# A change to a kernel

A Trainium2 kernel in Tile. Each change is traced through the code before it is run; then its result is given, and at the end why.

## The inputs

From the reference program:

~~~python
D_MODEL = 1024
BATCH = 1
SEQ = 2048
DEPTH = 1
N_ATTN_HEADS = 8
HEAD_DIM = 64
ATTN_WIDTH = N_ATTN_HEADS * HEAD_DIM
DILATED_PATTERNS = ((128, 1), (512, 4), (2048, 16))
SPAN = 128
MAX_DILATION = 16
PAD_MULT = MAX_DILATION * SPAN
LRU_WIDTH = D_MODEL // 2
N_LRU_BLOCKS = 8
LRU_BLOCK = LRU_WIDTH // N_LRU_BLOCKS
CONV_WIDTH = 4
LRU_C = 8.0
MIX_WIDTH = ATTN_WIDTH + LRU_WIDTH
IN_WIDTH = 3 * ATTN_WIDTH + 2 * LRU_WIDTH
D_FF = 4 * D_MODEL
NORM_EPS = 1e-6
kernel_name = "hybrid_dilated_attn_rglru_block"
_drawn_inputs = setup_inputs
def setup_inputs(seed: int = 0) -> dict:
    key = jax.random.key(seed)
    ks = jax.random.split(key, 20)
    f32 = jnp.float32
    def gain(k):
        return 1.0 + 0.05 * jax.random.normal(k, (DEPTH, D_MODEL), f32)
    u = jax.random.uniform(ks[10], (DEPTH, LRU_WIDTH), f32, 0.9, 0.999)
    a0 = u ** (1.0 / LRU_C)
    lru_lambda = jnp.log(a0) - jnp.log1p(-a0)
    return {
        "x": jax.random.normal(ks[0], (BATCH, SEQ, D_MODEL), f32),
        "mix_norm_pre": gain(ks[1]),
        "mix_norm_post": gain(ks[2]),
        "mlp_norm_pre": gain(ks[3]),
        "mlp_norm_post": gain(ks[4]),
        "w_in": jax.random.normal(ks[5], (DEPTH, D_MODEL, IN_WIDTH), f32) * D_MODEL ** -0.5,
        "conv_w": jax.random.normal(ks[6], (DEPTH, CONV_WIDTH, LRU_WIDTH), f32) * CONV_WIDTH ** -0.5,
        "conv_b": 0.01 * jax.random.normal(ks[7], (DEPTH, LRU_WIDTH), f32),
        "w_rgate": jax.random.normal(ks[8], (DEPTH, N_LRU_BLOCKS, LRU_BLOCK, LRU_BLOCK), f32) * LRU_BLOCK ** -0.5,
        "b_rgate": 0.01 * jax.random.normal(ks[9], (DEPTH, LRU_WIDTH), f32),
        "w_igate": jax.random.normal(ks[11], (DEPTH, N_LRU_BLOCKS, LRU_BLOCK, LRU_BLOCK), f32) * LRU_BLOCK ** -0.5,
        "b_igate": 0.01 * jax.random.normal(ks[12], (DEPTH, LRU_WIDTH), f32),
        "lru_lambda": lru_lambda,
        "w_out": jax.random.normal(ks[13], (DEPTH, MIX_WIDTH, D_MODEL), f32) * MIX_WIDTH ** -0.5,
        "w_ff_in": jax.random.normal(ks[14], (DEPTH, D_MODEL, D_FF), f32) * D_MODEL ** -0.5,
        "w_ff_out": jax.random.normal(ks[15], (DEPTH, D_FF, D_MODEL), f32) * D_FF ** -0.5,
    }
def setup_inputs(seed=0):
    import zlib
    import numpy as np
    out = dict(_drawn_inputs(seed))
    spreads = {}
    factors = {'b_rgate': 30.511, 'b_igate': 23.993}
    for name, (base, spread) in spreads.items():
        noise = np.random.default_rng([zlib.crc32(name.encode()), seed]).standard_normal(out[name].shape)
        drawn = base * np.exp(spread * noise) if base else spread * noise
        out[name] = __import__('jax').numpy.asarray(drawn.astype(out[name].dtype))
    for name, factor in factors.items():
        out[name] = (out[name] * factor).astype(out[name].dtype)
    return out
~~~

## The kernel

This version passes the check below. Parts that the changes do not touch are left out, as marked.

~~~python
import collections
import contextlib
import numpy as np
import concourse.bass as bass
import concourse.tile as tile
from concourse import mybir
F32 = mybir.dt.float32
F32R = mybir.dt.float32r
AF = mybir.ActivationFunctionType
ALU = mybir.AluOpType
PSUM = bass.MemoryType.PSUM
DRAM = bass.MemoryType.DRAM
P = 128
S = 2048
D = 1024
KT = D // P
TB = 512
NTB = S // TB
HD = 64
NP = 4
NQ = S // P
DFF = 4096
HT = 1024
FT = DFF // P
FC = 2
NC = 4
MR = P // NC
NBH = HT // TB
NQH = HT // P
SQ2PI = 0.7978845608028654
EPS = 1e-6
NEG = -1.0e30
def f32(ap):
    return ap.bitcast(F32)
# ... lines 35 to 38 left out
def split(nc, hi, lo, src, lo_eng=None):
    return (nc.scalar.copy(out=hi, in_=src),
            (lo_eng or nc.vector).tensor_tensor(out=lo, in0=src, in1=f32(hi), op=ALU.subtract))
def rsqrt_mean(nc, pool, ss, k, name, eps, e=None):
    v = e or nc.vector
    ms = pool.tile([P, k], F32, tag="rs_ms", bufs=2, name=f"ms_{name}")
    sd = pool.tile([P, k], F32, tag="rs_sd", bufs=2, name=f"sd_{name}")
    r0 = pool.tile([P, k], F32, tag="rs_r0", bufs=2, name=f"r0_{name}")
    t = pool.tile([P, k], F32, tag="rs_t", bufs=2, name=f"t_{name}")
    r = pool.tile([P, k], F32, tag="rs_r", bufs=4, name=f"r_{name}")
    nc.scalar.activation(out=sd, in_=ss, func=AF.Sqrt, scale=1.0 / D, bias=eps)
    v.tensor_scalar(out=ms, in0=ss, scalar1=-0.5 / D, scalar2=-0.5 * EPS, op0=ALU.mult, op1=ALU.add)
    nc.vector.reciprocal(out=r0, in_=sd)
    if k == 1 and e is None:
        v.scalar_tensor_tensor(out=t, in0=r0, scalar=ms, in1=r0, op0=ALU.mult, op1=ALU.mult)
    else:
        v.tensor_tensor(out=t, in0=r0, in1=ms, op=ALU.mult)
        v.tensor_tensor(out=t, in0=t, in1=r0, op=ALU.mult)
    if e is None:
        v.scalar_tensor_tensor(out=r, in0=t, scalar=1.5, in1=r0, op0=ALU.add, op1=ALU.mult)
    else:
        v.tensor_scalar(out=t, in0=t, scalar1=1.5, scalar2=None, op0=ALU.add)
        v.tensor_tensor(out=r, in0=t, in1=r0, op=ALU.mult)
    return r
# ... lines 63 to 65 left out
class Project:
    def __init__(self, tc, p, pa, pl, bank, cst, scr, x, xT, g1, w_in):
        self.tc, self.nc, self.p, self.pa, self.bank, self.cst, self.scr = tc, tc.nc, p, pa, bank, cst, scr
        self.x, self.xT, self.w_in, self.pl, self.norm, self.ahead = x, xT, w_in, pl, {}, {}
        self.h, self.bc, self.lo = [None] * NBH, [None] * NBH, tc.nc.gpsimd
# ... lines 71 to 73 left out
        self.ahead[hf, ct] = self.load_w(hf, ct)
    def load_w(self, hf, ct, lo_eng=None, px=None):
        if (hf, ct) in self.ahead:
            return self.ahead.pop((hf, ct))
        nc, p = self.nc, px or self.p
        hi = p.tile([P, KT, P], F32R, tag="wH", bufs=4 if px else 2, name=f"wH{hf}_{ct}")
        lo = p.tile([P, KT, P], F32R, tag="wL", bufs=4 if px else 2, name=f"wL{hf}_{ct}")
# ... lines 81 to 88 left out
        hi = p.tile([P, KT, P], F32R, tag="wH", bufs=4, name=f"wH0_{ct}")
        lo = p.tile([P, KT, P], F32R, tag="wL", bufs=4, name=f"wL0_{ct}")
        raws = [p.tile([P, KT // 2, P], F32, tag="wraw", bufs=6, name=f"wraw0_{ct}_{i}") for i in range(2)]
        jobs = list(START)
# ... lines 93 to 100 left out
    def load_norm(self, tb, px=None):
        nc, p = self.nc, self.p
        n = TB // P
        parts = 1 if px else 2
        w = D // parts
        ss = p.tile([P, 2, n], F32, tag="ss", bufs=2, name=f"ss{tb}")
# ... lines 107 to 117 left out
    def load_x(self, tb, px=None, also=None):
# ... lines 119 to 151 left out
        nc.scalar.copy(out=bcast, in_=pbc)
        self.bc[tb % NBH] = bcast
    def product(self, hf, ct, w, b, tag="P"):
        hi, lo = w
        pe = self.nc.tensor
        z = self.bank(tag, f"z{hf}_{ct}_{b}")
        for k in range(KT):
            hh, hl = self.h[b][k]
            pe.matmul(z, hi[:, k, :], hh, start=(k == 0), stop=False)
            pe.matmul(z, hi[:, k, :], hl, start=False, stop=False)
            pe.matmul(z, lo[:, k, :], hh, start=False, stop=(k == KT - 1))
        return z
    def qkv(self, hf, pr):
        nc, p, scr = self.nc, self.p, self.scr
        v, pe = nc.vector, nc.tensor
        last = hf == 0 and pr == NP - 1
# ... lines 168 to 223 left out
        v.reciprocal(out=q, in_=q)
# ... lines 225 to 242 left out
    def recurrent(self, hf, cs, w=None, px=None):
# ... lines 244 to 247 left out
    def recurrent_block(self, hf, c, b, wx, wg, px):
# ... lines 249 to 263 left out
        pr = self.bank("X", f"pr{n}")
# ... lines 265 to 296 left out
def attention(tc, p, bank, cst, scr, hf, mask_a_d, mask_b_d, pj, pw=None, px=None):
# ... lines 298 to 301 left out
    NX = 2 * (hf + 1)
    mask_a = p.tile([P, 2 * P], F32, tag="mask_a", name=f"mask_a{hf}")
    nc.sync.dma_start(out=mask_a, in_=mask_a_d)
    mask_b = p.tile([P, NX * P], F32, tag="mask_b", name=f"mask_b{hf}")
    nc.sync.dma_start(out=mask_b, in_=mask_b_d[:, (4 - NX) * P:])
    def runs(t):
        return t.rearrange("p (i c n m) -> p i n c m", c=NC, n=4, m=MR)
    def transpose_split(blocks, dst_h, dst_l, name):
        t = bank("pT", f"pT{hf}_{name}")
        for i, blk in enumerate(blocks):
            pe.transpose(t[:, i * P:(i + 1) * P], blk, ident)
        split(nc, dst_h, dst_l, t[:, 0:len(blocks) * P])
    def across(t, i):
        a = t[:, (i - 1) * TB + 3 * MR:(i + 1) * TB]
        return bass.AP(a.tensor, a.offset, [list(a.ap[0]), [3 * P + MR, 2], [P, NC], [1, MR]])
    def twice(t):
        row, *rest = [list(x) for x in t.ap]
        return bass.AP(t.tensor, t.offset, [row, [0, 2], *rest])
    def probs(part, n):
        tags, bufs, n = (("thA", "tlA"), 1, n) if part == "A" else (("thB", "tlB"), 2, n)
        return [p.tile([P, (8 if hf else n) * P], F32R, tag=t, bufs=bufs, name=f"{t}{hf}") for t in tags]
    def fold(dst, o, pat, **kw):
        t = p.tile([HD, TB], F32, tag="fold", bufs=1, name="fold")
        s.copy(out=t, in_=o[HD:P, :])
        v.tensor_tensor(out=dst, in0=o[0:HD, :].rearrange(pat, **kw), in1=t.rearrange(pat, **kw), op=ALU.add)
    def softmax_rows(st, u, cols, sp, sm, parts, mask, name):
        neg = p.tile([P, len(parts)], F32, tag="neg", bufs=4, name=f"neg{name}")
        for j, (c0, w) in enumerate(parts):
            v.tensor_tensor_reduce(out=sm[:, c0:c0 + w], in0=sp[:, c0:c0 + w], in1=mask[:, mask.shape[-1] - w:],
                                   scale=1.0, scalar=-3.0e38, op0=ALU.add, op1=ALU.max,
                                   accum_out=st[:, 0, u, cols[j]:cols[j] + 1])
        if len(parts) == 2 and cols[1] != cols[0] + 1:
            mx = st[:, 0, u, cols[0]:cols[1] + 1:cols[1] - cols[0]]
# ... lines 335 to 343 stand in the diff
        qs = pw.tile([P, HT], F32R, tag="w", bufs=WB, name=f"qs{n_}") if hf else p.tile([P, HT], F32R, tag="qs", bufs=2, name=f"qs{n_}")
        if px:
            kh, kl = [px.tile([P, NK], F32R, tag="r", bufs=4, name=f"k{x}{n_}") for x in "hl"]
        else:
            kh, kl = [p.tile([P, NK], F32R, tag=f"k{x}", bufs=2, name=f"k{x}{n_}") for x in "hl"]
        vb = p.tile([P, NX * NC, P], F32R, tag="vb", bufs=1 + hf, name=f"vb{n_}")
# ... lines 350 to 357 stand in the diff
                nc.sync.dma_start(out=f32(t[:, x * HT:(x + 1) * HT]), in_=f32(twice(scr["k"][x][pr][u, a])))
            yield
# ... lines 360 to 370 stand in the diff
        for c in range(NC):
            cs = slice(c * MR, (c + 1) * MR)
            for i in range(NBH):
# ... lines 374 to 396 stand in the diff
            n_ = f"{hf}_{2 * pr + u}"
            row = slice(u * HD, (u + 1) * HD)
            ud = slice(u * P, (u + 1) * P)
            get, loc = head(u), {}
            def scores(b2):
                qs, kh, kl, vb, qa = get()
                ka = runs(kh), runs(kl)
                n0 = 4 * b + 2 * b2
                sp = bank("S", f"S{n_}_{n0}")
                sm = p.tile([P, TB], F32, tag="sm", bufs=SMB[hf], name=f"sm{n_}_{n0}")
                parts = []
                for j in range(2):
                    n = hf * NQH + n0 + j
                    q = qa[:, (n0 + j) * P:(n0 + j + 1) * P]
                    i, r = divmod(n, 4)
                    w = (2 if n else 1) * P
                    c0 = 2 * P * (j + 1) - w
                    parts.append((c0, w))
                    dst = sp[:, c0:c0 + w].rearrange("p (n c m) -> p n c m", c=NC, m=MR)
                    for x, t in enumerate((kh, kl)):
                        if r:
                            keys = ka[x][:, i, r - 1:r + 1]
                        elif n:
                            keys = across(t, i)
# ... lines 421 to 428 stand in the diff
                th, tl = loc["p"]
                sm, s0 = loc[b2]
                ts = slice(4 * b2 * P + s0, 4 * (b2 + 1) * P)
                transpose_split([sm[:, i:i + P] for i in range(s0, TB, P)], th[:, ts], tl[:, ts], f"{n_}_{b}_{b2}")
            def values():
                th, tl = loc["p"]
                o = bank("o", f"oA{n_}_{b}")
                keys = [(4 * b + j, (2 * j + 1) * P, min(2 * j + 3, 8) * P) for j in (0, 2, 1, 3)]
                keys.insert(2, (4 * b - 1, 0, P))
                keys = [k for k in keys if k[0] + hf >= 0]
                for i, (kb, c0, c1) in enumerate(keys):
                    j = c0 // (2 * P)
                    dst = o[:, j * P:j * P + c1 - c0]
                    for x in (th, tl):
                        pe.matmul(dst, env["va"][:, kb + hf, ud], x[:, c0:c1], start=(i == 0 and x is th),
                                  stop=(i == len(keys) - 1 and x is tl))
                fold(runs(env["na"])[row, b], o, "p (n c m) -> p n c m", c=NC, m=MR)
            return [lambda i=i: scores(i) for i in range(2)], [lambda i=i: turn(i) for i in range(2)], values
        held = {}
        def part_b(u, c):
            n_ = f"{hf}_{2 * pr + u}"
# ... lines 450 to 456 left out
            sms, parts = {}, []
            def scores(i):
                qs, kh, kl, vb, qa = get()
                kx = [t.rearrange("p (x c m) -> p c x m", c=NC, m=P) for t in (kh, kl)]
                w = (2 * hf + i + 1) * P
                if i == 0 or hf:
                    loc["s"] = (bank("S", f"SB{n_}_{c}_{i}"),
                                p.tile([P, TB], F32, tag="sm", bufs=SMB[hf], name=f"smB{n_}_{c}_{i}"))
                    parts.clear()
                sp, sm = loc["s"]
                c0 = sum(x[1] for x in parts)
                parts.append((c0, w))
                sms[i] = (sm, c0)
                q = qs[:, (i * NC + c) * P:(i * NC + c + 1) * P]
                dst = sp[:, c0:c0 + w].rearrange("p (x m) -> p x m", m=P)
                pe.matmul(dst, q, kx[0][:, c, 0:w // P], start=True, stop=False)
# ... lines 473 to 479 stand in the diff
                th, tl = loc["p"]
                ts = slice(first[k], first[k] + len(groups[k]) * P)
                transpose_split([sms[i][0][:, sms[i][1] + x * P:sms[i][1] + (x + 1) * P] for x, i in groups[k]],
                                th[:, ts], tl[:, ts], f"B{n_}_{c}_{k}")
            def values():
                th, tl = loc["p"]
                vb = get()[3]
                if c % 2 == 0:
                    held["o"] = bank("o", f"oB{n_}_{c}")
                o = held["o"]
                for x in range(NX):
                    at = [k for k, t in enumerate(slots) if t[0] == x]
                    cols = slice(at[0] * P, (at[-1] + 1) * P)
                    step = at[-1] - at[0] if len(at) == 2 else 1
                    dst = o[:, (c % 2 + 1) * 2 * P - len(at) * P:(c % 2 + 1) * 2 * P]
                    for t in (th, tl):
                        pe.matmul(dst.rearrange("p (i m) -> p i m", m=P), vb[:, x * NC + c, :],
                                  t[:, cols].rearrange("p (i m) -> p i m", m=P)[:, ::step], start=(x == 0 and t is th),
                                  stop=(x == NX - 1 and t is tl))
                if c % 2:
                    dst = env["nb"].rearrange("p (i c m) -> p c i m", c=NC, m=P)[row, c - 1:c + 1]
                    fold(dst, o, "p (c i m) -> p c i m", c=2, m=P)
            return [lambda i=i: scores(i) for i in range(2)], [lambda k=k: turn(k) for k in range(len(groups))], values
        todo = []
# ... lines 504 to 510 stand in the diff
        dma = (g if hf else nc.sync).dma_start
        pst = bank("o", f"pst{hf}_{pr}")
        for k in range(2):
            sa = pj.tile([P, 4, 4, NC], F32, tag="sa", bufs=2, name=f"sa{hf}_{pr}_{k}")
            v.tensor_tensor(
                out=sa, in1=cst["sel"][:, 0:NC].unsqueeze(1).unsqueeze(1).to_broadcast([P, 4, 4, NC]), op=ALU.mult,
                in0=st["A"][:, k].rearrange("p u (i n) -> p n (u i)", n=4).unsqueeze(3).to_broadcast([P, 4, 4, NC]))
            for n in range(4):
# ... lines 519 to 524 stand in the diff
        v.tensor_copy(out=dd, in_=mA)
        v.tensor_tensor(out=gm, in0=mB, in1=dd, op=ALU.max)
        v.tensor_tensor(out=eA, in0=dd, in1=gm, op=ALU.subtract)
# ... lines 528 to 533 stand in the diff
        v.reciprocal(out=dd, in_=dd)
        v.tensor_tensor(out=eA, in0=eA, in1=dd, op=ALU.mult)
        v.tensor_tensor(out=eB, in0=eB, in1=dd, op=ALU.mult)
# ... lines 537 to 542 stand in the diff
            for i in range(2):
                for u in range(2):
                    dma(out=co[i][u * HD:(u + 1) * HD, :],
                        in_=scr["co"][hf][pr][i, u:u + 1, cs].partition_broadcast(HD))
            g.tensor_tensor(out=na[:, cs], in0=na[:, cs], in1=co[0], op=ALU.mult)
            g.tensor_tensor(out=nb[:, cs], in0=nb[:, cs], in1=co[1], op=ALU.mult)
            g.tensor_tensor(out=na[:, cs], in0=na[:, cs], in1=nb[:, cs], op=ALU.add)
            nc.gpsimd.dma_start(out=scr["mix"][hf][pr][:, cs], in_=na[:, cs])
    def pair(pr):
        todo, ending, _ = units(pr)
        for scores, turn, values in todo:
            if len(turn) == 2:
                for f, t in zip(scores, turn):
                    f()
                    t()
            else:
# ... lines 559 to 565 stand in the diff
RB = 4
GB = 6
SB = 4
BANKS = {"P": 2, "X": 1, "B": 2, "T": 2, "O": 1}
RINGS = {"A": "PPX", "C": "TTO"}
class Shared:
    def __init__(self, pg, bank):
        self.pg, self.bank = pg, bank
    def r(self, name, shape=(P, 4, TB)):
        return self.px.tile(list(shape), F32, tag="r", bufs=RB, name=name)
    def w(self, name, shape=(P, D)):
        return self.px.tile(list(shape), F32, tag="w", bufs=WB, name=name)
    def pair(self, name, shape):
        return [self.pg.tile(list(shape), F32R, tag=f"f{x}", bufs=GB, name=f"{name}{x}") for x in "HL"]
    def s(self, name, shape, dt=F32):
        return self.pg.tile(list(shape), dt, tag="s", bufs=SB, name=name)
def split_there(nc, hi, lo, lo_eng=None):
    split(nc, hi, lo, f32(lo), lo_eng)
def load_w_out(tc, p, w_out, hf, order, cst, between):
    nc = tc.nc
    wo = {}
    for k in reversed(order):
        wo[k] = [p.tile([P, D], F32R, tag=f"wo{x}{k}", name=f"wo{x}{hf}_{k}") for x in "HL"]
    for k in order:
        hi, lo = wo[k]
        between()
        with tc.issue_after(cst["load"].ins) if hf else contextlib.nullcontext():
            nc.sync.dma_start(out=f32(lo), in_=w_out[k])
        for i in range(2):
            ds = slice(i * TB, (i + 1) * TB)
            split_there(nc, hi[:, ds], lo[:, ds])
    return wo
class Norm:
    def __init__(self, nc, p, name, bufs=4):
        self.nc, self.st = nc, p.tile([P, 7], F32, tag="nm", bufs=bufs, name=f"nm_{name}")
        self.first, self.second = self.st[:, 0:1], self.st[:, 1:2]
    def half(self):
        e, st = self.nc.vector, self.st
        e.tensor_scalar(out=st[:, 2:3], in0=self.first, scalar1=1.0 / D, scalar2=EPS, op0=ALU.mult, op1=ALU.add)
        e.tensor_scalar(out=st[:, 3:4], in0=st[:, 2:3], scalar1=-0.5, scalar2=None, op0=ALU.mult)
    def full(self):
        v, st = self.nc.vector, self.st
        ss, c, h, r = self.second, st[:, 4:5], st[:, 5:6], st[:, 6:7]
        self.root = self.nc.scalar.activation(out=c, in_=ss, func=AF.Sqrt, scale=1.0 / D, bias=st[:, 2:3])
        v.tensor_scalar(out=h, in0=ss, scalar1=-0.5 / D, scalar2=st[:, 3:4], op0=ALU.mult, op1=ALU.add)
        v.reciprocal(out=c, in_=c)
# ... lines 612 to 614 left out
def mix_columns(nc, sh, scr, hf, order, t):
    mx = {}
    for g0 in range(0, KT, 4):
        n = f"{hf}_{t}_{g0}"
        hi, lo = sh.pair(f"m{n}", (P, 4, P))
# ... lines 620 to 625 left out
class OutProj:
    def __init__(self, tc, sh, p, scr, hf, wo, order, x, g2, g3):
        self.nc, self.sh, self.p, self.scr, self.hf, self.wo, self.order, self.x = tc.nc, sh, p, scr, hf, wo, order, x
        self.ahead = self.load(0)
# ... lines 630 to 634 left out
    def product(self, t, i, mx):
        pe, order = self.nc.tensor, self.order
        o = self.sh.bank("AC"[i], f"m{self.hf}_{t}_{i}")
        ds = slice(i * TB, (i + 1) * TB)
        for k in order:
            (mh, ml), (wh, wl) = mx[k], self.wo[k]
            pe.matmul(o, mh, wh[:, ds], start=(k == order[0]), stop=False)
            pe.matmul(o, mh, wl[:, ds], start=False, stop=False)
            pe.matmul(o, ml, wh[:, ds], start=False, stop=(k == order[-1]))
        return o
    def load(self, t):
        tt = self.hf * NQH + t
        xt = self.sh.w(f"xt{tt}")
        self.nc.sync.dma_start(out=xt, in_=self.x[tt * P:(tt + 1) * P, :])
        return xt
    def finish(self, t, m):
        nc, sh = self.nc, self.sh
        v, s = nc.vector, nc.scalar
        tt = self.hf * NQH + t
        n1, n2 = Norm(nc, self.p, f"m{tt}"), Norm(nc, self.p, f"x{tt}")
        half = [slice(i * TB, (i + 1) * TB) for i in range(2)]
        xt = self.ahead
        if t < NQH - 1:
            self.ahead = self.load(t + 1)
        x2 = sh.w(f"x2_{tt}")
        s.activation(out=x2[:, half[0]], in_=m[0], func=AF.Square, accum_out=n1.first)
        n1.half()
        last = s.activation(out=x2[:, half[1]], in_=m[1], func=AF.Square, accum_out=n1.second)
        self.squared = last
        r = n1.full()
        for i, ds in enumerate(half):
            v.scalar_tensor_tensor(out=x2[:, ds], in0=m[i], scalar=r, in1=self.gb[0][i], op0=ALU.mult, op1=ALU.mult)
            v.tensor_tensor(out=x2[:, ds], in0=x2[:, ds], in1=xt[:, ds], op=ALU.add)
            s.activation(out=xt[:, ds], in_=x2[:, ds], func=AF.Square, accum_out=(n2.second if i else n2.first))
            if i == 0:
                n2.half()
        self.stored = nc.gpsimd.dma_start(out=self.scr["x2"][tt], in_=x2)
        r = n2.full()
        self.rooted = n2.root
        for i, ds in enumerate(half):
            self.scaled = v.scalar_tensor_tensor(out=xt[:, ds], in0=x2[:, ds], scalar=r, in1=self.gb[1][i], op0=ALU.mult,
                                                 op1=ALU.mult)
        return xt
LEFT = {1: "A11", 2: "A12", 3: "S4", 4: "A22", 5: "S1", 6: "S2", 7: "S3"}
RIGHT = {1: "B11", 2: "B21", 3: "B22", 4: "T4", 5: "T1", 6: "T2", 7: "T3"}
# ... lines 680 to 689 left out
class Factors:
    EARLY, LATE = ("B11", "B21", "T3"), ("T2", "T4", "T1", "B22")
    def __init__(self, nc, sh, hf, pH):
        self.nc, self.sh, self.hf, self.H = nc, sh, hf, {}
# ... lines 694 to 725 left out
        (b11, t3), (b21, _) = self.R
        e.tensor_tensor(out=b11[:, :, cs], in0=t3[:, :, cs], in1=b11[:, :, cs], op=ALU.add)
        e.tensor_tensor(out=b21[:, :, cs], in0=b21[:, :, cs], in1=b11[:, :, cs], op=ALU.subtract)
    def late(self, b):
        (t2, _), (t4, b22) = self.R
        v = self.nc.vector
        for c in range(TB // P):
# ... lines 733 to 737 left out
            made = self.split(b, {"T2": t2, "T4": t4, "T1": t2, "B22": b22}[b], cs)
# ... lines 739 to 742 left out
def mlp_in(tc, sh, scr, hf, H, w1, w2, place):
    nc = tc.nc
    v, s, g, pe = nc.vector, nc.scalar, nc.gpsimd, nc.tensor
    def pair(j):
# ... lines 747 to 749 left out
        def load(f):
            if hf and j < 2:
                return None, None
            t = place[j] if f == 0 and j < 2 else sh.w(f"w1r{n}_{f}", (P, KT, P))
            nc.sync.dma_start(out=t, in_=w1[2 * j + f])
            return t[:, 0:KH], t[:, KH:KT]
# ... lines 756 to 765 left out
        def product(o, m, start):
            hi, lo = f[m]
            bh, bl = H[RIGHT[m]]
            for k in range(KH):
                pe.matmul(o, hi[:, k], bh[:, k], start=start and k == 0, stop=False, skip_group_check=True)
                pe.matmul(o, hi[:, k], bl[:, k], start=False, stop=False, skip_group_check=True)
                pe.matmul(o, lo[:, k], bh[:, k], start=False, stop=k == KH - 1, skip_group_check=True)
# ... lines 773 to 775 left out
        def add(t, o):
# ... lines 777 to 805 left out
        s.copy(out=z11, in_=a)
# ... lines 807 to 810 left out
        s.copy(out=z12, in_=a)
# ... lines 812 to 814 left out
        s.copy(out=z22, in_=a)
# ... lines 816 to 827 left out
        A = sh.r(f"as{n}")
# ... lines 829 to 831 left out
        g.dma_start(out=scr["a"][hf][j][:, 3:7], in_=A)
        if hf == 0 and j in (5, 9):
            w2_sums(v)
        yield
    def w2_sums(e):
        j = todo.pop(0)
# ... lines 838 to 841 left out
    todo = list(range(NJ))
    return [pair(j) for j in range(NJ)]
def mlp_in_rest(pairs):
    for j in range(0, NJ, 2):
        both = pairs[j:j + 2]
        for i in TURNS[min(j // 2, 2)]:
            next(both[i])
        if j == NJ - 2:
            yield
        for x in both:
            next(x)
TURNS = [(0, 0, 1, 1), (1, 1, 0, 0, 1, 1, 0, 1, 0, 0, 1, 1), (0, 0, 1, 1, 0, 0, 1, 1, 0, 1, 0, 0, 1, 1)]
def mlp_out(tc, sh, p, cst, scr, hf, w2, g4, out):
    nc = tc.nc
    v, s, g, pe = nc.vector, nc.scalar, nc.gpsimd, nc.tensor
    n4 = TB // P
    y = []
    plain = {1: 0, 2: 1, 3: 2}
    order = ORDER2[hf]
# ... lines 861 to 866 stand in the diff
        for x, src in (("a", scr["a"][hf][j][:, SCR[m]]),
                       ("b", scr["w2"][j][:, plain[m]] if m in plain else scr["b"][j][:, SCR_B[m]])):
            if at < GB // 2:
                hi, lo = sh.pair(f"{x}{n}", (P, TB))
            elif at < (GB + SB // 2) // 2:
                hi, lo = [sh.s(f"{x}{n}{y}", (P, TB), F32R) for y in "HL"]
            else:
# ... lines 874 to 881 stand in the diff
        ts = slice(t * P, (t + 1) * P)
        pe.matmul(o, ah[:, ts], bh, start=fresh and j == 0, stop=False, skip_group_check=True)
        pe.matmul(o, ah[:, ts], bl, start=False, stop=False, skip_group_check=True)
        pe.matmul(o, al[:, ts], bh, start=False, stop=j == NJ - 1, skip_group_check=True)
    def take(m, t, o):
        lo, hi = y[t], y[n4 + t]
        dst = {1: lo[:, left], 2: lo[:, left], 6: hi[:, left], 4: hi[:, left], 7: hi[:, right], 5: hi[:, right],
               3: lo[:, right]}[m]
        if m in (2, 4, 5 if hf else 7):
            v.tensor_tensor(out=dst, in0=o, in1=dst, op=ALU.add)
        else:
            s.copy(out=dst, in_=o)
    def gains():
        g4b.append(p.tile([P, D], F32, tag="g4b", name=f"g4b{hf}"))
        with tc.issue_after(cst["load"].ins):
            nc.sync.dma_start(out=g4b[0], in_=g4.partition_broadcast(P))
    def load_x2(tt):
        x2 = sh.w(f"x2e{tt}")
        with tc.issue_after(cst["load"].ins):
            nc.sync.dma_start(out=x2, in_=scr["x2"][tt])
# ... lines 902 to 919 stand in the diff
                nc.sync.dma_start(out=out[tt // NC, tt % NC][:, ds], in_=y[t][:, ds])
    def finish_left(t):
        tt = hf * NQH + t
        st = Norm(nc, p, f"y{tt}")
        x2 = load_x2(tt)
        sumsq(nc, p, st.first, y[t][:, left], f"y{tt}_0")
        st.half()
        g.tensor_tensor(out=y[t][:, left], in0=y[t][:, left], in1=g4b[0][:, left], op=ALU.mult)
        return st, x2
    def finish_right(t, o, st, x2):
        tt = hf * NQH + t
        sumsq(nc, p, st.second, o, f"y{tt}_1")
        v.tensor_tensor(out=y[t][:, right], in0=o, in1=g4b[0][:, right], op=ALU.mult)
        r = st.full()
# ... lines 934 to 951 stand in the diff
        for j in range(NJ):
            f = ahead.pop(0) if ahead else factors(m, j)
            if last and j >= NJ // 2:
                fs.append(f)
                continue
            for t in range(n4):
# ... lines 958 to 971 stand in the diff
                    product(o[t], t, j, fs[j - NJ // 2], fresh)
                    yield
                finish_right(t, o[t], *ends[t])
# ... lines 975 to 987 stand in the diff
        todo += [[*x, None] for x in parts]
        todo[-1][-1] = ending
        loads += load
    n = len(todo) // len(loads)
    for _ in range(4):
        fill(FIRSTFILL // 4)
# ... lines 994 to 1001 stand in the diff
            loads[0](False)
            if k % n == 3:
# ... lines 1004 to 1019 stand in the diff
ORDER2 = (1, 6, 5, 3, 2, 7, 4), (1, 2, 6, 7, 5, 4, 3)
START = ((0, 0, 2), (1, 2, 4), (3, 4, 8))
def trunk(tc, x, xT, g1, g2, g3, g4, w_in, conv_w, conv_b, w_r, b_r, w_i, b_i, lam, w_out, w1, w2,
          ident_d, sel_d, mask_a, mask_b, out):
    nc = tc.nc
    out = out[0].rearrange("(b m c) d -> b c m d", m=P, c=NC)
    def sb(name, side):
        return tc.tile_pool(name=name, bufs=1, side=side, reuse_waits="tile")
    def pp(name, side):
        return tc.tile_pool(name=name, bufs=1, side=side, space=PSUM, reuse_waits="tile")
    order = [4, 5, 6, 7, 0, 1, 2, 3]
    with (
        tc.tile_pool(name="cst", bufs=1, side="left") as c,
        tc.tile_pool(name="scr", bufs=1, space=DRAM) as d,
    ):
        cst = {}
        cst["ident"] = c.tile([P, P], F32, name="ident")
        nc.gpsimd.dma_start(out=cst["ident"], in_=ident_d)
        cst["sel"] = c.tile([P, NC + MR], F32, name="sel")
# ... lines 1039 to 1041 left out
        cst["eps"] = c.tile([P, 1], F32, name="eps")
        eps = c.tile([P, 1], F32, name="eps0")
        nc.vector.memset(eps, EPS)
        nc.scalar.activation(out=cst["eps"], in_=eps, func=AF.Identity)
# ... lines 1046 to 1048 left out
        scr = {
# ... lines 1050 to 1054 left out
            "x2": [d.tile([P, D], F32, name=f"sx2{i}") for i in range(S // P)],
# ... lines 1056 to 1062 left out
        banks = per.enter_context(pp("banks", "left"))
        turn = collections.Counter()
        def bank(tag, name):
            if tag in RINGS:
                turn[tag] += 1
                tag = RINGS[tag][turn[tag] % 3 - 1]
            return banks.tile([P, TB], F32, tag=tag, bufs=BANKS[tag], name=name)
        wst = contextlib.ExitStack()
        def load_wo(hf, between=lambda: None):
            return load_w_out(tc, wst.enter_context(sb(f"wo{hf}", "right")), scr["wout"], hf, order, cst, between)
        with contextlib.ExitStack() as st:
# ... lines 1074 to 1118 left out
            place = {"S": ("B", "B"), "pT": ("T", "T"), "o": ("O", "T")}
# ... lines 1120 to 1130 left out
        sh.px = per.enter_context(sb("px", "left"))
        def half(hf, wo, mx):
            with contextlib.ExitStack() as st:
                F = Factors(nc, sh, hf, st.enter_context(sb(f"hA{hf}", "left")))
                h2 = {}
                po = st.enter_context(sb(f"op{hf}", "left"))
                with contextlib.nullcontext():
                    place = [po.tile([P, 4, TB], F32, name="place1")] if hf else [
# ... lines 1139 to 1142 left out
                    for t in range(NQH):
# ... lines 1144 to 1148 left out
                        if t < NQH - 2:
                            with tc.issue_after(op.squared.ins):
                                mx.append(mix_columns(nc, sh, scr, hf, order, t + 2))
                    wst.close()
                    F.tiles(st.enter_context(sb(f"hB{hf}", "right")), F.LATE)
                    pairs = mlp_in(tc, sh, scr, hf, F.H, w1, w2, place)
                    next(pairs[0])
                    columns(NQH - 2)
                    for j in (0, 1, 1, 2):
                        next(pairs[j])
                    columns(NQH - 1)
                    for j in (2, 0):
                        next(pairs[j])
                    made = F.done
                    for step in (1, "T2", 0, "T4", 1, "T1", 0, 1, "B22"):
                        with tc.issue_after(made[0].ins), tc.issue_after(made[1].ins):
                            if step in F.LATE:
                                made = F.late(step)
                            else:
                                next(pairs[step])
                                made = made if hf else sh.made
                end = mlp_in_rest(pairs)
                next(end)
            return end
        def run_all(steps):
            for _ in steps:
                pass
        with per, tc.manual_schedule(engines={mybir.EngineType.PE}):
            end = half(0, wo, ready)
            with sb("y0", "left") as p:
                rest = mlp_out(tc, sh, p, cst, scr, 0, w2, g4, out)
# ... lines 1180 to 1187 stand in the diff
                    ready = [mix_columns(nc, sh, scr, 1, order, t) for t in range(2)]
            end = half(1, wo, ready)
            with sb("y1", "left") as p:
                rest = mlp_out(tc, sh, p, cst, scr, 1, w2, g4, out)
                next(rest)
                run_all(end)
                run_all(rest)
FIRST = 0
SH = 2
ORDER = "q00 r02 q01 a0 r03 q02 a1 q03 x2 x3 a2 q10 a3"
BETWEEN = "r10 r11 r12 r13"
LATER = "q11 q12 q13"
def _by_residue(t):
    return t.reshape(NTB, P, NC, -1).transpose(0, 2, 1, 3).reshape(t.shape)
def _constants():
    run = np.arange(P).reshape(MR, NC).T.reshape(-1)
    dist = run[:, None] + P - np.concatenate([run, run + P])[None, :]
    mask_a = np.where((dist >= 0) & (dist <= P), 0.0, NEG).astype(np.float32)
    dist = np.arange(P)[:, None] + 3 * P - np.arange(4 * P)[None, :]
    mult = ((dist >= 0) & (dist <= P)) * 1 + ((dist >= 0) & (dist % 4 == 0))
    mask_b = np.where(mult > 0, np.log(np.maximum(mult, 1)), NEG).astype(np.float32)
    i = np.arange(P)[:, None]
    sel = np.concatenate([i // MR == np.arange(NC), i % MR == np.arange(MR)], axis=1).astype(np.float32)
    return np.eye(P, dtype=np.float32), sel, mask_a, mask_b
def _layout(inp):
# ... lines 1213 to 1215 left out
    ident, sel, mask_a, mask_b = _constants()
# ... lines 1217 to 1229 left out
def kernel(**inputs):
# ... lines 1231 to 1234 left out
    for i, a in enumerate(_layout(inputs)):
        a = np.ascontiguousarray(a)
        arrays[f"in_{i}_dram"] = a
        args.append(nc.dram_tensor(f"in_{i}_dram", a.shape, mybir.dt.from_np(a.dtype), kind="ExternalInput").ap())
# ... lines 1239 to 1243 left out
~~~

## The check

Each version is built for the chip and then run in the instruction-level simulator with its race detector on. The run must end, and the outputs must be finite and agree with the reference within bounds. A version can fail by a data race, a semaphore race, a deadlock, NaN or inf, wrong values, a read of memory that it has not written, or a refusal by the build. The simulator fills memory that was never written with NaN and refuses most reads of bytes that still belong to an earlier tile. Tile gives a tile its slot at its first write; tiles of one tag take their slots in the order in which the code first writes them, while other ready work may be reordered; a deadlock over slots is found when the kernel is built. The race detector takes semaphore waits and drains, with what follows from them, as order. Queue order serves between TensorE's matmuls and transposes, except in the row-tile case below; on another engine it does not order a compute instruction's write after an earlier compute instruction's read, whatever the distance. It also counts as data races, when nothing orders them, two engines on one PSUM bank and 32-partition quadrant, reads included; two matmuls from different row tiles of one tiling mode into one bank and quadrant; and two Pool instructions in which different Q7 cores both read or both write the same 16 partitions, the cores being counted from each operand's start partition. A wait on an engine's compute instruction covers its earlier compute instructions. Most reads of SBUF or PSUM bytes last written under another tensor's name are refused, padding included.

## Change 1, to the kernel above

~~~diff
--- before.py
+++ after.py
@@ -335,9 +335,13 @@
         else:
             mx = st[:, 0, u, cols[0]:cols[0] + len(parts)]
         v.tensor_scalar(out=neg, in0=mx, scalar1=-1.0, scalar2=None, op0=ALU.mult)
-        for j, (c0, w) in enumerate(parts):
-            s.activation(out=sm[:, c0:c0 + w], in_=sm[:, c0:c0 + w], func=AF.Exp, bias=neg[:, j:j + 1],
-                         accum_out=st[:, 1, u, cols[j]:cols[j] + 1])
+        def exps(parts=list(parts)):
+            for j, (c0, w) in enumerate(parts):
+                s.activation(out=sm[:, c0:c0 + w], in_=sm[:, c0:c0 + w], func=AF.Exp, bias=neg[:, j:j + 1],
+                             accum_out=st[:, 1, u, cols[j]:cols[j] + 1])
+        if hf:
+            return exps
+        exps()
     def head_loads(pr, u):
         n_ = f"{hf}_{2 * pr + u}"
         ud = slice(u * P, (u + 1) * P)
@@ -350,8 +354,11 @@
         qa = (pw or p).tile([P, HT], F32R, tag="w" if hf else "qa", bufs=WB if hf else 1, name=f"qa{n_}")
         yield qs, kh, kl, vb, qa
         nc.sync.dma_start(out=f32(qs), in_=f32(scr["q"][hf][pr][u].rearrange("a c t -> c a t")))
-        for i in range(NBH):
-            v.tensor_copy(out=qa[:, i * TB:(i + 1) * TB].rearrange("p (n c m) -> p n c m", c=NC, m=MR), in_=runs(qs)[:, i])
+        def by_runs():
+            for i in range(NBH):
+                v.tensor_copy(out=qa[:, i * TB:(i + 1) * TB].rearrange("p (n c m) -> p n c m", c=NC, m=MR), in_=runs(qs)[:, i])
+        if not hf:
+            by_runs()
         yield
         for a, t in ((0, kh), (1, kl)):
             for x in range(hf + 1):
@@ -360,11 +367,16 @@
         for x in range(hf + 1):
             nc.sync.dma_start(out=f32(vb[:, x * NQH:(x + 1) * NQH, :]),
                               in_=f32(scr["v"][x][pr].rearrange("(g p) d -> p g d", p=P)[:, :, ud]))
+        if hf:
+            by_runs()
     def pair_loads(pr):
         n_ = f"{hf}_{pr}"
         st = {k: pj.tile([P, 2, 2, NQH], F32, tag=f"st{k}", bufs=2, name=f"st{k}{n_}") for k in "AB"}
         na = pj.tile([P, HT], F32, tag="na", bufs=1 + hf, name=f"na{n_}")
         nb = pj.tile([P, HT], F32, tag="nb", bufs=1 + hf, name=f"nb{n_}")
+        return st, na, nb
+    def values_a(pr):
+        n_ = f"{hf}_{pr}"
         va = p.tile([P, NQH + hf, 2 * P], F32R, tag="va", bufs=1, name=f"va{n_}")
         if hf:
             nc.sync.dma_start(out=f32(va[:, 0, :]), in_=f32(scr["v"][0][pr][TB:HT, :].rearrange("(c n m) d -> c m n d", c=NC, m=MR)[:, :, 3]))
@@ -374,23 +386,26 @@
                 t0 = i * TB + c * P
                 (g if hf else nc.sync).dma_start(out=f32(va[cs, hf + 4 * i:hf + 4 * i + 4, :]),
                                                  in_=f32(scr["v"][hf][pr][t0:t0 + P, :].rearrange("(n m) d -> m n d", m=MR)))
-        return st, na, nb, va
+        return va
     def units(pr):
         env = {}
         def pair_env():
             if not env:
-                env["st"], env["na"], env["nb"], env["va"] = pair_loads(pr)
+                env["st"], env["na"], env["nb"] = pair_loads(pr)
+                if not hf:
+                    env["va"] = values_a(pr)
         def head(u):
             def get(rest=True):
                 pair_env()
                 if u not in env:
                     env["l", u] = head_loads(pr, u)
                     env[u] = next(env["l", u])
-                behind = tc.issue_after(cst["load"].ins) if hf else contextlib.nullcontext()
-                with behind:
-                    for _ in env["l", u]:
-                        if not rest:
-                            break
+                for _ in env["l", u]:
+                    if not rest:
+                        break
+                else:
+                    if "va" not in env:
+                        env["va"] = values_a(pr)
                 return env[u]
             return get
         def part_a(u, b):
@@ -421,8 +436,8 @@
                         else:
                             keys = ka[x][:, 0, 0:1]
                         pe.matmul(dst, q, keys, start=(x == 0), stop=(x == 1))
-                softmax_rows(env["st"]["A"], u, (n0, n0 + 1), sp, sm, parts, mask_a, f"{n_}_{n0}")
                 loc[b2] = sm, parts[0][0]
+                return softmax_rows(env["st"]["A"], u, (n0, n0 + 1), sp, sm, parts, mask_a, f"{n_}_{n0}")
             def turn(b2):
                 if "p" not in loc:
                     loc["p"] = probs("A", 8)
@@ -473,7 +488,7 @@
                 pe.matmul(dst, q, kx[1][:, c, 0:w // P], start=False, stop=True)
                 if i or hf:
                     cols = [(i + 1 - len(parts) + j) * NC + c for j in range(len(parts))]
-                    softmax_rows(env["st"]["B"], u, cols, sp, sm, parts, mask_b, f"B{n_}_{c}_{i}")
+                    return softmax_rows(env["st"]["B"], u, cols, sp, sm, parts, mask_b, f"B{n_}_{c}_{i}")
             def turn(k):
                 if "p" not in loc:
                     loc["p"] = probs("B", 7 if hf else 3)
@@ -504,7 +519,7 @@
         for u in range(2):
             todo += [part_a(u, b) for b in range(NBH)] + [part_b(u, c) for c in range(NC)]
         def ending():
-            join(pr, env["st"], env["na"], env["nb"])
+            return join(pr, env["st"], env["na"], env["nb"])
         return todo, ending, [head(u) for u in range(2)]
     def join(pr, st, na, nb):
         R = 2 * NQH
@@ -519,6 +534,7 @@
                 pe.matmul(pst[0:R, k * P + n * MR:k * P + (n + 1) * MR], sa[:, n].rearrange("p a c -> p (a c)"), cst["sel"][:, NC:],
                           start=True, stop=True)
             pe.transpose(pst[0:R, (2 + k) * P:(3 + k) * P], st["B"][:, k].rearrange("p u n -> p (u n)"), ident)
+        yield
         mA, dA, mB, dB = [pst[0:R, i * P:(i + 1) * P] for i in range(4)]
         jt = pj.tile([P, TB], F32, tag="jt", bufs=1, name=f"jt{hf}_{pr}")
         gm, eA, eB, dd = [jt[0:R, i * P:(i + 1) * P] for i in range(4)]
@@ -528,6 +544,7 @@
         v.tensor_tensor(out=eB, in0=mB, in1=gm, op=ALU.subtract)
         s.activation(out=eA, in_=eA, func=AF.Exp)
         s.activation(out=eB, in_=eB, func=AF.Exp)
+        yield
         v.tensor_tensor(out=dd, in0=dA, in1=eA, op=ALU.mult)
         v.tensor_tensor(out=gm, in0=dB, in1=eB, op=ALU.mult)
         v.tensor_tensor(out=dd, in0=dd, in1=gm, op=ALU.add)
@@ -537,6 +554,7 @@
         for i, e in enumerate((eA, eB)):
             dma(out=scr["co"][hf][pr][i].rearrange("h (n j) -> (h n) j", j=P), in_=e)
         for b in range(NBH):
+            yield
             cs = slice(b * TB, (b + 1) * TB)
             cc = (pw or p).tile([P, 2, TB], F32, tag="w" if hf else "co", bufs=WB if hf else 1, name=f"co{hf}_{pr}_{b}")
             co = [cc[:, i] for i in range(2)]
@@ -559,7 +577,8 @@
                 for f in scores + turn:
                     f()
             values()
-        ending()
+        for _ in ending():
+            pass
     return units if hf else pair
 SMB = (3, 4)
 WB = 5
@@ -861,6 +880,11 @@
     m_at = {m: i for i, m in enumerate(order)}
     left, right = slice(0, TB), slice(TB, D)
     def factors(m, j):
+        parts = load(m, j)
+        for hi, lo in parts:
+            split_there(nc, hi, lo)
+        return [*parts[0], *parts[1]]
+    def load(m, j):
         n = f"{hf}_{m}_{j}"
         at = j if hf else (m_at[m] * NJ + j) % 4
         parts = []
@@ -874,8 +898,7 @@
                 hi, lo = [p.tile([P, TB], F32R, tag="e", bufs=4 * NJ - 2 * GB - SB, name=f"{x}{n}{y}") for y in "HL"]
             with tc.issue_after(cst["load"].ins) if "load" in cst else contextlib.nullcontext():
                 cst["load"] = nc.sync.dma_start(out=f32(lo), in_=src)
-            split_there(nc, hi, lo)
-            parts += [hi, lo]
+            parts.append((hi, lo))
         return parts
     def product(o, t, j, fs, fresh):
         ah, al, bh, bl = fs
@@ -902,18 +925,24 @@
         return x2
     def finish(t):
         tt = hf * NQH + t
-        ss = p.tile([P, 1], F32, tag="ssy", bufs=2, name=f"ssy{tt}")
+        ss, c, h, r = [p.tile([P, 1], F32, tag=f"ss{k}", bufs=2, name=f"ss{k}{tt}") for k in range(4)]
         sumsq(nc, p, ss, y[t], f"y{tt}")
+        v.tensor_scalar(out=h, in0=ss, scalar1=-0.5 / D, scalar2=-0.5 * EPS, op0=ALU.mult, op1=ALU.add)
+        if hf:
+            x2 = load_x2(tt)
+            for ds in (left, right):
+                g.tensor_tensor(out=y[t][:, ds], in0=y[t][:, ds], in1=g4b[0][:, ds], op=ALU.mult)
+        yield
+        s.activation(out=c, in_=ss, func=AF.Sqrt, scale=1.0 / D, bias=cst["eps"])
+        yield
+        v.reciprocal(out=c, in_=c)
+        v.scalar_tensor_tensor(out=h, in0=c, scalar=h, in1=c, op0=ALU.mult, op1=ALU.mult)
+        v.scalar_tensor_tensor(out=r, in0=h, scalar=1.5, in1=c, op0=ALU.add, op1=ALU.mult)
         if hf == 0:
-            r = rsqrt_mean(nc, p, ss, 1, f"y{tt}", cst["eps"])
             v.scalar_tensor_tensor(out=y[t], in0=y[t], scalar=r, in1=g4b[0], op0=ALU.mult, op1=ALU.mult)
             g.dma_start(out=y[t], in_=scr["x2"][tt], accum_op=ALU.add)
             g.dma_start(out=out[tt // NC, tt % NC], in_=y[t])
             return
-        x2 = load_x2(tt)
-        for ds in (left, right):
-            g.tensor_tensor(out=y[t][:, ds], in0=y[t][:, ds], in1=g4b[0][:, ds], op=ALU.mult)
-        r = rsqrt_mean(nc, p, ss, 1, f"y{tt}", cst["eps"])
         for ds in (left, right):
             v.scalar_tensor_tensor(out=y[t][:, ds], in0=y[t][:, ds], scalar=r, in1=x2[:, ds], op0=ALU.mult, op1=ALU.add)
             with tc.issue_after(cst["load"].ins):
@@ -934,18 +963,57 @@
         for ds in (left, right):
             v.scalar_tensor_tensor(out=y[t][:, ds], in0=y[t][:, ds], scalar=r, in1=x2[:, ds], op0=ALU.mult, op1=ALU.add)
             nc.sync.dma_start(out=out[tt // NC, tt % NC][:, ds], in_=y[t][:, ds])
+    g4b, banks = [], {}
+    if hf == 0:
+        sets = [(m, j) for m in order for j in range(NJ)]
+        made, jobs = {}, []
+        def part(i, x, k):
+            hi, lo = made[i][x]
+            if k == 0:
+                s.copy(out=hi, in_=f32(lo))
+            else:
+                v.tensor_tensor(out=lo, in0=f32(lo), in1=f32(hi), op=ALU.subtract)
+        for i in range(3):
+            made[i] = load(*sets[i])
+        for k in range(4):
+            part(0, k // 2, k % 2)
+        yield
+        y += [p.tile([P, D], F32, tag=f"y{t}", name=f"y{hf}_{t}") for t in range(NQH)]
+        for i, (m, j) in enumerate(sets):
+            if j == 0:
+                if m in (1, 2, 7):
+                    o = [sh.bank(x, f"o{hf}_{m}_{t}") for t, x in enumerate("AOAA")]
+                if m == 2:
+                    gains()
+            if i + 3 < len(sets):
+                made[i + 3] = load(*sets[i + 3])
+            (ah, al), (bh, bl) = made.pop(i)
+            for t in range(n4):
+                product(o[t], t, j, (ah, al, bh, bl), m in (1, 2, 7))
+                if i + 1 < len(sets):
+                    part(i + 1, t // 2, t % 2)
+                if j == NJ - 1:
+                    take(m, t, o[t])
+                    if m in (2, 4):
+                        jobs.append(finish(t if m == 2 else n4 + t))
+                if jobs and next(jobs[0], True):
+                    jobs.pop(0)
+                yield
+        for job in jobs:
+            for _ in job:
+                pass
+        return
     ahead = [factors(order[0], j) for j in range(3)]
     yield
-    g4b, banks = [], {}
     for m, then in zip(order, (*order[1:], None)):
         fresh = m in (1, 2, 7)
         if fresh:
-            o = [sh.bank(x, f"o{hf}_{m}_{t}") for t, x in enumerate("AOAA" if m == 1 or hf == 0 else "BBTT")]
+            o = [sh.bank(x, f"o{hf}_{m}_{t}") for t, x in enumerate("AOAA" if m == 1 else "BBTT")]
             banks.update({k: o for k in {1: (1, 6, 5, 3), 2: (2,), 7: (7, 4)}[m]})
         o = banks[m]
         if m == 2:
             gains()
-        last = hf == 1 and m == order[-1]
+        last = m == order[-1]
         if last:
             ends = [finish_left(t) for t in range(n4)]
         fs = []
@@ -958,14 +1026,11 @@
                 product(o[t], t, j, f, fresh)
                 yield
         if then:
-            ahead = [factors(then, j) for j in range(NJ if hf and then == order[-1] else 3)]
+            ahead = [factors(then, j) for j in range(NJ if then == order[-1] else 3)]
         if not y:
-            if hf:
-                for i in range(4):
-                    y2 = sh.r(f"y{hf}_{i}").rearrange("p a d -> p (a d)")
-                    y += [y2[:, :D], y2[:, D:]]
-            else:
-                y += [p.tile([P, D], F32, tag=f"y{t}", name=f"y{hf}_{t}") for t in range(NQH)]
+            for i in range(4):
+                y2 = sh.r(f"y{hf}_{i}").rearrange("p a d -> p (a d)")
+                y += [y2[:, :D], y2[:, D:]]
         for t in range(n4):
             if last:
                 for j in range(NJ // 2, NJ):
@@ -975,13 +1040,17 @@
                 continue
             take(m, t, o[t])
             if m == 4:
-                finish(n4 + t)
-            elif m == 2 and hf == 0:
-                finish(t)
+                for _ in finish(n4 + t):
+                    pass
 def interleave(units, rest):
-    def fill(n):
-        for _ in range(n):
+    ends = []
+    def fill(n, then=None):
+        for i in range(n):
             next(rest, None)
+            if i == 0 and then:
+                then()
+        if ends and next(ends[0], True):
+            ends.pop(0)
     todo, loads = [], []
     for pr in range(NP):
         parts, ending, load = units(pr)
@@ -994,8 +1063,7 @@
         loads[0](False)
     loads.pop(0)
     for f in todo[0][0]:
-        f()
-        fill(2)
+        fill(2, f())
     for k, (_, turn, values, ending) in enumerate(todo):
         ahead = todo[k + 1][0] if k + 1 < len(todo) else [lambda: None] * 2
         if k % n < 4 and loads:
@@ -1004,16 +1072,15 @@
                 loads.pop(0)
         turn[0]()
         fill(2)
-        ahead[0]()
-        fill(2)
+        fill(2, ahead[0]())
         turn[1]()
         fill(2)
-        ahead[1]()
-        fill(1 if k + n >= len(todo) else 2 - k % 2)
+        fill(1 if k + n >= len(todo) else 2 - k % 2, ahead[1]())
         values()
         if ending:
-            fill(2)
-            ending()
+            ends.append(ending())
+    while ends:
+        fill(1)
 FIRSTFILL = 32
 NJ = FT // 2
 KH = KT // 2
@@ -1180,8 +1247,9 @@
                 next(rest)
                 run_all(end)
                 with sb("at1", "right") as pa:
-                    interleave(attention(tc, pa, lambda k, n: bank(place[k][1], n), cst, scr, 1, mask_a, mask_b, p,
-                                         sh.px, sh.px), rest)
+                    with tc.manual_schedule(engines={mybir.EngineType.Activation, mybir.EngineType.DVE, mybir.EngineType.SP}):
+                        interleave(attention(tc, pa, lambda k, n: bank(place[k][1], n), cst, scr, 1, mask_a, mask_b, p,
+                                             sh.px, sh.px), rest)
                 wo = load_wo(1, lambda: [next(rest, None) for _ in range(4)])
                 run_all(rest)
                 with tc.issue_after(cst["load"].ins):
~~~

### Trace

1. Hunks in order.
- softmax_rows: the Exp loop becomes `exps`, returned unissued for hf=1; touches `sm`, `neg` (bufs 4), `st`.
- head_loads: the `qa` copies (`by_runs`) move behind the k and `vb` loads for hf=1; `qa` and `qs` share tag "w" (WB=5).
- pair_loads/values_a: `va` (bufs 1) gets its own function.
- units/get: `issue_after` is dropped; for hf=1 `va` loads once a head's loads are exhausted.
- both `scores` return `exps`; `ending` returns `join`, now a generator with yields; `pair` drains it.
- mlp_out: `load` is separated from `factors`; `finish` becomes a generator with tags ss0..ss3; new hf=0 pipeline `made`/`part`/`jobs`; the old loop serves hf=1 only.
- interleave: `fill(n, then)` issues `then` after one product and advances `ends[0]` once per call.
- trunk: interleave runs under `manual_schedule` for Activation, DVE and SP; PE is already under it.

2. Deferred Exp. `parts=list(parts)` is copied at definition, so `parts.clear()` in part_b's next `scores` does not reach it. `fill(2, ahead[0]())` issues the Exp at i==0, before `turn` of that unit. On the last trips `1 if k + n >= len(todo)` or `2 - k % 2` is at least 1, so i==0 always occurs. For the final k, `lambda: None` gives `then=None`. One `neg` is pending at a time against 4 slots. Closed.

3. `qa` and `va` before their first read. `scores` calls `get()` with rest=True, which exhausts head_loads, so `by_runs` is traced before the matmul on `qa`. The `else` then sets `env["va"]` before any `values()`. The yields after creation are: qs, kh, kl. The fourth `get(False)` runs `vb`, `by_runs`, and ends the loop without break. With n = 24/4... recount: todo has 4 pairs × 2 heads × 6 = 48 units and loads has 8, so n=6. `k % n < 4` gives four calls, the last at k%6==3. Each head is complete before its scores.

4. `va` with one slot. Pair pr+1's head 0 finishes loading at k=12pr+9. Pair pr's `va` readers are part_a `values` at k=12pr+0,1,6,7, traced earlier on PE. The write waits on earlier work only. `vb` has 2 slots: head h+1's load follows head h-1's last read, traced a head earlier.

5. hf=0 pipeline, slots. NJ=16, 7×16=112 sets. `at = (m_at*16 + j) % 4 = i % 4`. at 0..2 take `sh.pair` (fH/fL, 6 slots each, two tiles per set); at 3 takes tag "s" (4 slots, four tiles per set). `(GB + SB//2)//2 = 4`, so tag "e" is unused for hf=0. Among any four consecutive sets i..i+3, three use f (6 slots) and one uses s. Load i+3 reuses the slots of set i-1, whose products are traced already. i=0: load 3 into s. i=1: load 4 reuses set 0. i=109..111: no load, and `part` stops at i+1=112. Exactly full, with no overrun. Whether `mlp_in` still holds f/s tiles when sets 0..2 load sits in left-out lines. Those three early loads match the old `ahead` of three, with fewer H slots taken now.

6. Split order. `part(i+1, t//2, t%2)` gives a-hi, a-lo, b-hi, b-lo across t=0..3, all before set i+1's products. The instructions equal `split` with `src=f32(lo)`. fH tiles are first written in set order.

7. PSUM and `take`. Order for hf=0 is 1,6,5,3,2,7,4. `o` is renewed at m=1,2,7, so 6,5,3 accumulate on m=1's banks, 2 stands alone, and 4 follows 7. This equals the old `banks` map. "AOAA" yields P,O,P,X. `take(m,t,o[t])` follows product j=15 of the same t. The next write to that bank comes four products later and waits on the take. ACT's takes wait only on products traced earlier.

8. `jobs`. A bare `yield` returns None, so `next(job, True)` is falsy until exhaustion: three calls per job, one call per product. For m=2, job 0 starts at t=0, right after its take. y[t] left comes from m=1,2 and right from m=3, both done. Four jobs finish in 12 products. Jobs run serially, so ss tags with bufs 2 suffice. For m=4, y[4+t] left (6,4) and right (5,7) are complete, and the trailing loop drains leftovers. `gains()` at m=2, j=0 precedes its first use.

9. `finish` arithmetic. h=-ms/2, c=1/sqrt(ms), h=c·h·c, r=(h+1.5)·c, as in `rsqrt_mean`. `scalar=h` with `out=h` is one [P,1] element per partition within one instruction. All operands start at partition 0. Tag names ss0..ss3 are new in pools y0/y1.

10. `join` as a generator: PSUM tag of `pst`. The call maps `bank(place[k][1], n)` with `"o": ("O","T")` and `"pT": ("T","T")`, so `pst`, `oA`, `oB` and every `pT` share tag T with 2 slots. `ending()` is appended after `values()` of k=11. `pst` is written at the end of the next `fill`, after `turn[0]` of k=12 (pT#1). Trace: pT#1, fill [stage 1: `pst` written], scores, fill [stage 2: mA, mB read], `turn[1]` (pT#2), fill [stage 3: dA, dB read], fill, `values` (oA). While `pst` holds one slot, pT#2 needs pT#1's slot, freed by its split, traced earlier. oA comes after stage 3. k=12 is a part_a unit, so `held["o"]` is not live. No cycle on T.

11. Tag "w" under fixed queue order. The `cc` stages run at the fourth fill of k=12 and the first of k=13. Live "w" tiles then: `qs`, `qa` of the current head (2), the next head's `qs` loaded at k=12 (3), `cc` b=0 (4), `cc` b=1 (5). The next `qa` arrives at k=15. hf=0 `finish` takes no `x2` tile. The previous head's `qa` and `qs` have readers traced by k=10. Could a slot be awaited from later work? `cc` readers are Pool instructions waiting on DVE's stage 3, traced earlier. If slots come from a free pool this fits exactly. Whether other "w" or "r" tiles stay live from `mlp_in` lies in left-out lines.

12. `st`, `na`, `nb` have 2 slots for hf=1. Pair pr+1 uses the second while join(pr) ends by k=13. Pair pr+2 first writes near k=23. `jt` and `sa` are used by one join at a time. `while ends: fill(1)` drains the last join.

13. SP in fixed order. Factor loads wait on earlier products or on `scr` stores from Pool. k loads use "r" (4 slots, two heads): head h+1's `kh` reuses head h-1's, last read in scores traced before k%6==1. `va[:, 0]` waits on k=7's values. All point backward in trace order.

14. Weighing. No read precedes its write, the accumulation map is unchanged, and every slot wait found points at earlier-traced work. The riskiest new item is `pst` held on tag T across three fills under fixed ACT/DVE/PE order. It is closed by the stage-3 reads `in0=dA`, `in0=dB` being traced before the next `bank("o", f"oA...")`. The remaining risk is a slot deadlock in the exactly full "w" and f tags. The forecast is a pass.

Verdict before the run: it passes the check (chance of passing: 75 in 100).

### Result

The version passed the check.

## Why change 1 passed

A near version deadlocked:

~~~text
DeadlockException: Deadlock detected!
Tile va1_1_10527 (needed by I-10529, InstDMACopy from kernel.py::384) is waiting for a slot of tag 'va' of pool 'at1' (bufs=1); all of that tag's slots are held by va1_0_9779.
If the tiles on a line above must be live at the same time, raise bufs= for their tag or give some of them another tag.
  line 1300, in kernel: with tile.TileContext(nc, schedule_with_timeline_sim=True) as tc:
~~~

From that version to this one:

~~~diff
--- before.py
+++ after.py
@@ -375,4 +375,7 @@
         na = pj.tile([P, HT], F32, tag="na", bufs=1 + hf, name=f"na{n_}")
         nb = pj.tile([P, HT], F32, tag="nb", bufs=1 + hf, name=f"nb{n_}")
+        return st, na, nb
+    def values_a(pr):
+        n_ = f"{hf}_{pr}"
         va = p.tile([P, NQH + hf, 2 * P], F32R, tag="va", bufs=1, name=f"va{n_}")
         if hf:
@@ -384,10 +387,12 @@
                 (g if hf else nc.sync).dma_start(out=f32(va[cs, hf + 4 * i:hf + 4 * i + 4, :]),
                                                  in_=f32(scr["v"][hf][pr][t0:t0 + P, :].rearrange("(n m) d -> m n d", m=MR)))
-        return st, na, nb, va
+        return va
     def units(pr):
         env = {}
         def pair_env():
             if not env:
-                env["st"], env["na"], env["nb"], env["va"] = pair_loads(pr)
+                env["st"], env["na"], env["nb"] = pair_loads(pr)
+                if not hf:
+                    env["va"] = values_a(pr)
         def head(u):
             def get(rest=True):
@@ -399,4 +404,7 @@
                     if not rest:
                         break
+                else:
+                    if "va" not in env:
+                        env["va"] = values_a(pr)
                 return env[u]
             return get
~~~

The tightest place was `va`, tag "va" with `bufs=1`, with SP, Activation and DVE under `manual_schedule`. The rule comes from the message and the check: a tile takes its slot at its first write and waits while all of the tag's slots are held, and a cycle is found at build; here `va1_0` holds the one slot until its readers finish.

In `interleave`, n = 48/8 = 6. Pair 1's first head loads at k=6, 7, 8, 9, while `values()` of part_a reads `va1_0` at k=0, 1, 6, 7.

The near version wrote `va1_1` from `pair_env()` at k=6, ahead of two of those readers. By the hunk header, `kernel.py::384` is `(g if hf else nc.sync).dma_start(out=f32(va[cs, ...`. For hf=1 that DMA is issued from Pool, which is not under `manual_schedule`; the SP load of `va[:, 0, :]` traced just before it needs the same slot. The message gives no cycle. The likely one: the SP load of `va[:, 0, :]` stalls the factor loads behind it, `part` waits for them on Activation, and `turn[1]`'s `split` and `values()` at k=7 stand behind `part`. No program resulted.

This version calls `values_a(pr)` in the `else:` of `for _ in env["l", u]`, under `if "va" not in env`. That is first reached on the fourth `get(False)`, at k=9, after both readers are traced.

The original kernel also loaded `va` in `pair_loads`, but those three queues were not in fixed order, so ready work could likely pass the stalled load.

The trace in hindsight. Step 4 decided it: the `va` load at k=12pr+9 follows its readers at 12pr+0, 1, 6, 7, resting on step 3's count of four `get(False)` calls and n=6. Step 14 ranked `pst` on tag T as riskiest, while the near version failed on `va`. Step 5 (f/s tiles from `mlp_in`) and step 11 (other "w" or "r" tiles) rested on left-out lines. Step 7's "P,O,P,X" assumed the phase of `turn` and an unprinted `sh.bank`. The build's success settles the slot doubts on "w", f and T for the build. A chip run: not run.

To carry over. When a change puts queues under `manual_schedule`, find the loop trip at which each prefetched single-slot tile is first written, and confirm that the last readers of the previous holder are traced before it.
